# A change to a kernel

A Trainium2 kernel in raw Bass. Each change is traced through the code before it is run; then its result is given, and at the end why.

## The inputs

From the reference program:

~~~python
D_MODEL = 1024
BATCH = 1
SEQ = 1024
DEPTH = 1
N_MLA_HEADS = 4
MLA_NOPE_DIM = 64
MLA_ROPE_DIM = 32
MLA_QK_DIM = MLA_NOPE_DIM + MLA_ROPE_DIM
MLA_V_DIM = 64
MLA_Q_RANK = 384
MLA_KV_RANK = 256
MLA_WIDTH = N_MLA_HEADS * MLA_V_DIM
N_FOX_HEADS = 4
FOX_HEAD_DIM = 64
FOX_WIDTH = N_FOX_HEADS * FOX_HEAD_DIM
FOX_FORGET_BIAS_INIT = 3.0
S5_GROUPS = 16
S5_GROUP_CH = 16
S5_STATE = 64
S5_WIDTH = S5_GROUPS * S5_GROUP_CH
N_BRANCHES = 3
BRANCH_WIDTH = 256
D_FF = 2816
CONV_WIDTH = 3
Q_BLOCK = 128
ROPE_THETA = 10000.0
NORM_EPS = 1e-6
NEG_INF = -1e30
IN_WIDTHS = (MLA_Q_RANK, MLA_KV_RANK, MLA_ROPE_DIM,
             FOX_WIDTH, FOX_WIDTH, FOX_WIDTH, N_FOX_HEADS,
             S5_WIDTH, N_BRANCHES * D_MODEL)
D_IN = sum(IN_WIDTHS)
kernel_name = "hybrid_mla_fox_s5_gated_trunk"
~~~

The reference program's inputs, by name, type and shape:

~~~text
x: float32 [1, 1024, 1024]
positions: int32 [1, 1024]
attn_norm_g: float32 [1, 1024]
w_in: float32 [1, 1024, 4772]
q_lat_norm_g: float32 [1, 384]
w_uq: float32 [1, 384, 4, 96]
kv_lat_norm_g: float32 [1, 256]
w_ukv: float32 [1, 256, 4, 128]
mla_q_norm_g: float32 [1, 96]
mla_k_norm_g: float32 [1, 96]
fox_q_norm_g: float32 [1, 64]
fox_k_norm_g: float32 [1, 64]
fox_f_bias: float32 [1, 4]
s5_lambda_re: float32 [1, 16, 64]
s5_lambda_im: float32 [1, 16, 64]
s5_b_re: float32 [1, 16, 64, 16]
s5_b_im: float32 [1, 16, 64, 16]
s5_c_re: float32 [1, 16, 16, 64]
s5_c_im: float32 [1, 16, 16, 64]
s5_d: float32 [1, 16, 16]
s5_log_step: float32 [1, 16]
s5_w_glu: float32 [1, 256, 256]
s5_b_glu: float32 [1, 256]
w_branch: float32 [1, 3, 256, 1024]
w_out: float32 [1, 1024, 1024]
ffn_norm_g: float32 [1, 1024]
w_up: float32 [1, 1024, 5632]
ffn_conv_w: float32 [1, 3, 5632]
w_down: float32 [1, 2816, 1024]
~~~

## The kernel

This version passes the check below. Parts that the changes do not touch are left out, as marked.

~~~python
from contextlib import ExitStack
import math
import numpy as np
import concourse.bass as bass
from concourse import mybir
F32 = mybir.dt.float32
F32R = mybir.dt.float32r
BF16 = mybir.dt.bfloat16
I32 = mybir.dt.int32
ALU = mybir.AluOpType
ACT = mybir.ActivationFunctionType
AX = mybir.AxisListType
P = 128
T, D, KD = 1024, 1024, 8
TT = T // P
BANK = 512
Q_RANK, KV_RANK = 384, 256
H, NOPE, ROPE = 4, 64, 32
QK = NOPE + ROPE
VD = 64
FH, FD = 4, 64
GR, GC, ST = 16, 16, 64
CH = 8
NCH = T // CH
FF, CONV = 2816, 3
EPS = 1e-6
NEG = -1e30
C_Q, C_KV, C_KR = 0, Q_RANK, Q_RANK + KV_RANK
C_FQ = C_KR + ROPE
C_FK, C_FV = C_FQ + 256, C_FQ + 512
C_F = C_FQ + 768
C_U = C_F + FH
C_G = C_U + 256
RW = 128 * 256
FW = 74 * 256
class Chain:
# ... lines 37 to 41 left out
    def __call__(self, ins):
        ins.then_inc(self.sem, 1)
        self.n += 1
        self.eng.wait_ge(self.sem, self.n if self.base is None else self.base + self.n)
        return ins
class Memory:
    pass
class Programs:
    def __init__(self, scalar, vector, tensor, gpsimd=None, sync=None, done=None):
        self.scalar, self.vector, self.tensor = scalar, vector, tensor
        self.gpsimd, self.sync, self.done = gpsimd, sync, done
def cols(tensor, off, *dims):
    n = math.prod(dims)
    ap = tensor[:, off:off + n]
    if len(dims) == 1:
        return ap
    names = "abcd"[:len(dims)]
    return ap.rearrange(f"p ({' '.join(names)}) -> p {' '.join(names)}",
                        **{k: v for k, v in zip(names[1:], dims[1:])})
def setup(nc, ctx, ins):
    m = Memory()
    m.nc, m.ctx, m.ins = nc, ctx, ins
# ... lines 64 to 69 left out
    m.R = m.sb("split_arena", [P, RW], F32R)
    m.F = m.sb("plain_arena", [P, FW], F32)
# ... lines 72 to 77 left out
    m.g_attn, m.g_ffn = m.colv[:, 132:140], m.colv[:, 140:148]
    m.g_qlat, m.g_kvlat, m.b_glu = m.colv[:, 148:151], m.colv[:, 151:153], m.colv[:, 153:155]
    m.rowg = m.sb("rowg", [P, 2 * QK + 2 * FD + FH])
    m.stat = m.sb("stat", [P, 64])
    m.statb = m.sb("statb", [P, 64])
    m.cidx = m.sb("cidx", [P, P])
    m.ps = ctx.enter_context(nc.psum_tensor("ps", [P, 8, BANK], F32))
# ... lines 85 to 91 stand in the diff
def reuse_semaphores(m):
    with m.nc.Block() as block:
        @block.sync
        def _(sp):
            for s in m.held:
                sp.sem_clear(s)
    m.scope.close()
    m.scope, m.held = m.ctx.enter_context(ExitStack()), []
def f32(ap):
    return ap.bitcast(F32)
class NormAndTurn:
    def __init__(self, m, tag, gain, squares_to, scaled_to):
        self.m, self.gain, self.squares_to, self.scaled_to = m, gain, squares_to, scaled_to
        self.rows = cols(m.F, 0, TT, D)
        self.sq_done, self.ms_done, self.rstd_done, self.scaled, self.turned, self.hi_done, self.done = (
            m.sem(f"{tag}_{n}") for n in ("sq", "ms", "rstd", "scaled", "turned", "hi", "lo"))
        self.ssq, self.rstd, self.expo = m.stat[:, 0:TT], m.stat[:, 8:8 + TT], m.stat[:, 16:16 + TT]
    def square(self, act, i):
        self.m.nc.scalar.activation(self.squares_to(i), self.rows[:, i, :], ACT.Square,
                                    accum_out=self.ssq[:, i:i + 1]).then_inc(self.sq_done, 1)
        act.wait_ge(self.sq_done, i + 1)
    def mean(self, dve, i):
        dve.wait_ge(self.sq_done, i + 1)
        self.m.nc.vector.tensor_scalar(self.ssq[:, i:i + 1], self.ssq[:, i:i + 1], 1.0 / D, EPS, ALU.mult, ALU.add).then_inc(self.ms_done, 1)
# ... lines 116 to 122 left out
    def scale(self, dve, i):
        dve.wait_ge(self.rstd_done, i + 1)
        self.m.nc.vector.tensor_scalar(self.scaled_to[:, i, :], self.rows[:, i, :], self.rstd[:, i:i + 1], None, ALU.mult).then_inc(self.scaled, 1)
    def turn(self, pe, fills):
        for n in fills:
            half, k = divmod(n, KD)
            if k == 0:
                pe.wait_ge(self.scaled, 4 * half + 4)
            if n >= 4:
                pe.wait_ge(self.done, n - 3)
            for j in range(4):
                t = self.m.nc.tensor.transpose(self.m.ps[:, n % 4, j * P:(j + 1) * P],
                                               self.scaled_to[:, 4 * half + j, k * P:(k + 1) * P], self.m.ident[:])
            t.then_inc(self.turned, 1)
    def hi(self, act, fills):
        for n in fills:
            half, k = divmod(n, KD)
            act.wait_ge(self.turned, n + 1)
            self.m.nc.scalar.activation(self.m.h_hi[:, k, half * BANK:(half + 1) * BANK], self.m.ps[:, n % 4, :],
                                        ACT.Copy, scale=self.gain[:, k:k + 1]).then_inc(self.hi_done, 1)
    def lo(self, dve, fills):
        for n in fills:
            half, k = divmod(n, KD)
            cut = slice(half * BANK, (half + 1) * BANK)
            dve.wait_ge(self.hi_done, n + 1)
            self.m.nc.vector.scalar_tensor_tensor(out=self.m.h_lo[:, k, cut], in0=self.m.ps[:, n % 4, :], scalar=self.gain[:, k:k + 1],
                                                  in1=f32(self.m.h_hi[:, k, cut]), op0=ALU.mult, op1=ALU.subtract).then_inc(self.done, 1)
# ... lines 150 to 208 stand in the diff
            m.pool_step.on(pool)
            m.pool_step(nc.gpsimd.memset(m.ident[:], 0.0))
            m.pool_step(nc.gpsimd.affine_select(out=m.ident[:], in_=m.ident[:], compare_op=ALU.not_equal, fill=1.0,
                                                base=0, pattern=[[-1, P]], channel_multiplier=1))
            m.pool_step(nc.gpsimd.tensor_copy(m.identb[:], m.ident[:]))
            m.pool_step(nc.gpsimd.memset(m.maskb[:], 0.0))
            nc.gpsimd.affine_select(out=m.maskb[:], in_=m.maskb[:], compare_op=ALU.is_ge, fill=NEG,
                                    base=0, pattern=[[-1, P]], channel_multiplier=1).then_inc(const, 1)
            pool.wait_ge(const, 1)
            nrm.powers(pool)
            m.gate_fill.gpsimd(pool, 1)
        @block.tensor
        def _(pe):
            pe.wait_ge(const, 1)
            pe.wait_ge(vec_in, 96)
# ... lines 224 to 254 stand in the diff
            act.dma_start(m.vecs[0:44, :].rearrange("f (j c) -> f j c", j=CONV),
                         cw.rearrange("j (f c) -> f j c", c=P)).then_inc(vec_in, 16)
            at = 44
            for v in (m.ins["attn_norm_g"], m.ins["ffn_norm_g"], m.ins["q_lat_norm_g"], m.ins["kv_lat_norm_g"], m.ins["s5_b_glu"]):
# ... lines 259 to 314 stand in the diff
class GateFill:
    PER_HALF = 3 * KD
    def __init__(self, m, plan):
        self.m = m
        self.banks = [banks[i % len(banks)] for units, banks in plan for i in range(2 * units)]
        self.count = len(self.banks) // 2
        at = 2 * KD * T
        self.raw, self.stage = cols(m.F, 17920, KD, P), cols(m.F, 17408, BANK)
        at += 12 * T
        self.w_hi = [cols(m.R, at + 2 * i * T, KD, P) for i in range(2)]
        self.w_lo = [cols(m.R, at + (2 * i + 1) * T, KD, P) for i in range(2)]
        self.w_in, self.hi, self.lo, self.half_mm, self.out, self.stored = (
            m.sem(f"gate_{n}") for n in ("w_in", "hi", "lo", "mm", "out", "stored"))
        self.at = {"pe": 0, "act": 0}
        self.copied = self.split = self.loaded = self.saved = 0
        self.w_src = m.ins["w_in"][0].rearrange("(k p) n -> p k n", p=P)
    def load(self, sp):
        u, self.loaded = self.loaded, self.loaded + 1
        if u < self.count:
            d, n = divmod(u, 3)
            if u:
                sp.wait_ge(self.lo, u)
            sp.dma_start(self.raw, self.w_src[:, :, C_G + n * D + d * P:C_G + n * D + (d + 1) * P]).then_inc(self.w_in, 16)
# ... lines 338 to 346 left out
    def tensor(self, pe, n):
        m, nc = self.m, self.m.nc
        for i in range(self.at["pe"], self.at["pe"] + n):
# ... lines 350 to 352 left out
            if j == 0:
                pe.wait_ge(self.lo, u + 1)
# ... lines 355 to 357 left out
            w = (self.w_hi, self.w_hi, self.w_lo)[which][u % 2]
            src = (m.h_hi, m.h_lo, m.h_hi)[which]
            mm = nc.tensor.matmul(m.ps[:, self.banks[half], :], w[:, k, :], src[:, k, h * BANK:(h + 1) * BANK], start=(j == 0), stop=(j == self.PER_HALF - 1))
            if j == self.PER_HALF - 1:
                mm.then_inc(self.half_mm, 1)
        self.at["pe"] += n
    def scalar(self, act, n):
        m, nc = self.m, self.m.nc
        for i in range(self.at["act"], self.at["act"] + n):
# ... lines 367 to 369 left out
            if self.copied < half:
# ... lines 371 to 373 left out
        self.at["act"] += n
    def split_hi(self, act, u):
        if u < self.count:
# ... lines 377 to 379 left out
            self.m.nc.scalar.activation(self.w_hi[u % 2], self.raw, ACT.Copy).then_inc(self.hi, 1)
    def copy_made(self, act):
        while (self.copied + 1) * self.PER_HALF <= self.at["act"]:
            self.copy_out(act)
    def copy_out(self, act):
        act.wait_ge(self.half_mm, self.copied + 1)
        if self.copied:
            act.wait_ge(self.stored, 16 * self.copied)
        self.m.nc.scalar.activation(self.stage, self.m.ps[:, self.banks[self.copied], :], ACT.Copy).then_inc(self.out, 1)
        self.copied += 1
    def gpsimd(self, pool, n):
        for u in range(self.split, min(self.split + n, self.count)):
            pool.wait_ge(self.hi, u + 1)
            self.m.nc.gpsimd.tensor_tensor(self.w_lo[u % 2], self.raw, f32(self.w_hi[u % 2]), ALU.subtract).then_inc(self.lo, 1)
# ... lines 394 to 403 left out
def attention(m, tag, kd, q_of, k_of, v_of, q_t, k_t, p_buf, pt_buf, branch, ready, fill):
    nc, ps = m.nc, m.ps
    scores, negmax, exped, normed, filled, copied, pv, o_hi, o_lo, rs = (
        m.sem(f"{tag}_{n}") for n in ("scores", "negmax", "exp", "norm", "filled", "copied", "pv", "o_hi", "o_lo", "recip"))
    nmax, rsum, rinv = m.stat[:, 0:2], m.stat[:, 2:4], m.stat[:, 4:6]
    S = [m.ps[:, 0:2, :].rearrange("p b n -> p (b n)"), m.ps[:, 2:4, :].rearrange("p b n -> p (b n)")]
# ... lines 410 to 426 left out
    for what, n in order:
# ... lines 428 to 430 left out
        elif what == "t":
            tiles = n % TT + 1
            fills += [("p", n, a, min(4, tiles - a)) for a in range(0, tiles, 4)]
            t_until[n] = len(fills)
    def tensor(pe):
        ready(pe)
        f = 0
        for what, n in order:
# ... lines 439 to 451 left out
            elif what == "s":
# ... lines 453 to 457 left out
                for a in range(0, keys, BANK):
                    b = min(keys, a + BANK)
                    diag = b == keys
                    mm = nc.tensor.matmul(S[n % 2][:, a:b], q_t[h % nb][0:kd, i * P:(i + 1) * P], k_t[h % nb][0:kd, a:b],
                                          start=True, stop=not diag)
                mm = nc.tensor.matmul(S[n % 2][:, keys - P:keys], m.identb[:], m.maskb[:], start=False, stop=True)
# ... lines 464 to 474 left out
            else:
# ... lines 476 to 479 left out
                rows = slice(64 * (h % 2), 64 * (h % 2) + 64)
                for j in range(i + 1):
                    mm = nc.tensor.matmul(ps[rows, 6, (i % 4) * P:(i % 4 + 1) * P], v_of(h, j),
                                          pt_buf[n % 2][:, j * P:(j + 1) * P], start=(j == 0), stop=(j == i))
                mm.then_inc(pv, 1)
    def out_rows(g):
        h, half = divmod(g, 2)
        rows = slice(64 * (h % 2), 64 * (h % 2) + 64)
        k = 2 * branch + h // 2
        return rows, k, slice(half * BANK, (half + 1) * BANK)
    def scalar(act):
        f = 0
        for what, n in order:
# ... lines 493 to 520 left out
            if what == "v" and n % 4 == 3:
                g = n // 4
                rows, k, cut = out_rows(g)
                act.wait_ge(pv, n + 1)
                nc.scalar.activation(m.br_hi[rows, k, cut], ps[rows, 6, :], ACT.Copy).then_inc(o_hi, 1)
    def vector(dve):
        for what, n in order:
# ... lines 528 to 538 left out
            elif what == "v" and n % 4 == 3:
                g = n // 4
                rows, k, cut = out_rows(g)
# ... lines 542 to 545 left out
def stage_fox(m):
# ... lines 547 to 561 left out
    W0 = 2 * KD * T
    m.br_hi = cols(m.R, W0, 6, T)
    m.br_lo = cols(m.R, W0 + 6 * T, 6, T)
    sq_done, ms_done, rstd_done, const, z_done, e_done, log_done, sum_done, prep = (
# ... lines 566 to 661 left out
def stage_mla(m):
    nc = m.nc
    lat = cols(m.F, 0, TT, 672)
# ... lines 665 to 683 left out
    lat_in, w_in, pos_in, const, pos_t, sq_done, ms_done, rstd_done, ang_done, rope_done, scaled, filled, copied, q_prod, kv_prod, q_out, kv_out, prep = (
# ... lines 685 to 692 left out
    J = GR // 2
# ... lines 694 to 697 left out
    m.s5_rows_in, m.s5_c_in, m.s5_b_in = (m.sem(f"s5_{n}_in") for n in ("rows", "c", "b"))
    with nc.Block() as block:
        @block.sync
        def _(sp):
            sp.dma_start(pos_i.bitcast(I32)[0:TT, :], m.ins["positions"][0].rearrange("(i p) -> i p", p=P)).then_inc(pos_in, 16)
            sp.wait_ge(m.spill, 32)
            sp.dma_start(lat.rearrange("p a b -> p (a b)"), m.scr_lat).then_inc(lat_in, 16)
            sp.dma_start(w_uq, m.ins["w_uq"][0].rearrange("(k p) h d -> p k (h d)", p=P)).then_inc(w_in, 16)
            for r in range(2):
                sp.dma_start(w_ukv[r], m.ins["w_ukv"][0, r * P:(r + 1) * P].rearrange("p h d -> p (h d)")).then_inc(w_in, 16)
            for i, v in enumerate((m.ins["s5_lambda_re"], m.ins["s5_lambda_im"])):
                sp.dma_start(m.s5_rows[i], v[0].rearrange("(j g) p -> j (g p)", g=2)).then_inc(m.s5_rows_in, 16)
            sp.dma_start(m.s5_log_step, m.ins["s5_log_step"][0].rearrange("(j g) -> j g", g=2)).then_inc(m.s5_rows_in, 16)
            for i, v in enumerate((m.ins["s5_c_re"], m.ins["s5_c_im"])):
                vj = v[0].rearrange("(j g) h p -> g j h p", g=2)
                for g in range(2):
                    for j in range(GR // 2):
                        sp.dma_start(m.s5_c[i][j * GC:(j + 1) * GC, g * ST:(g + 1) * ST], vj[g, j]).then_inc(m.s5_c_in, 16)
# ... lines 716 to 732 left out
        def _(act):
# ... lines 734 to 737 left out
            for f in range(10):
# ... lines 739 to 741 left out
                nc.scalar.activation(lat_t[:, r, half * BANK:(half + 1) * BANK], m.ps[:, f % 4, :], ACT.Copy, scale=g).then_inc(copied, 1)
            for t in range(TT):
                act.wait_ge(q_prod, t + 1)
                nc.scalar.activation(q[:, t].rearrange("p h d -> p (h d)"), m.ps[:, t % 4, 0:H * QK], ACT.Copy).then_inc(q_out, 1)
# ... lines 746 to 749 left out
        def _(pe):
# ... lines 751 to 756 left out
            for r in range(5):
                for half in range(2):
                    if f >= 4:
                        pe.wait_ge(copied, f - 3)
                    for j in range(4):
                        tr = nc.tensor.transpose(m.ps[:, f % 4, j * P:(j + 1) * P], lat[:, 4 * half + j, r * P:(r + 1) * P], m.ident[:])
                    tr.then_inc(filled, 1)
                    f += 1
            pe.wait_ge(copied, 10)
            pe.wait_ge(w_in, 48)
            for t in range(TT):
                if t >= 4:
                    pe.wait_ge(q_out, t - 3)
                for r in range(3):
                    mm = nc.tensor.matmul(m.ps[:, t % 4, 0:H * QK], lat_t[:, r, t * P:(t + 1) * P], w_uq[:, r, :], start=(r == 0), stop=(r == 2))
                mm.then_inc(q_prod, 1)
                if t >= 2:
                    pe.wait_ge(kv_out, t - 1)
                for r in range(2):
                    mm = nc.tensor.matmul(m.ps[:, 4 + t % 2, :], lat_t[:, 3 + r, t * P:(t + 1) * P], w_ukv[r], start=(r == 0), stop=(r == 1))
                mm.then_inc(kv_prod, 1)
# ... lines 778 to 780 left out
        def _(dve):
# ... lines 782 to 787 left out
            for n, (a, b) in enumerate(((0, Q_RANK), (Q_RANK, Q_RANK + KV_RANK))):
                part = lsq[:, :, 0:b - a]
                step(V.tensor_tensor(part, lat[:, :, a:b], lat[:, :, a:b], ALU.mult))
                step(V.tensor_reduce(ssq[:, 8 * n:8 * n + 8], part, AX.X, ALU.add))
                ins = V.tensor_scalar(ssq[:, 8 * n:8 * n + 8], ssq[:, 8 * n:8 * n + 8], 1.0 / (b - a), EPS, ALU.mult, ALU.add)
                ins.then_inc(ms_done, 1) if n else step(ins)
# ... lines 794 to 800 left out
            for n, (a, b) in enumerate(((0, Q_RANK), (Q_RANK, Q_RANK + KV_RANK))):
                V.tensor_tensor(lat[:, :, a:b], lat[:, :, a:b], rstd[:, 8 * n:8 * n + 8].unsqueeze(2).to_broadcast([P, TT, b - a]),
                                ALU.mult).then_inc(scaled, 1)
            step(V.tensor_copy(kr, lat[:, :, C_KR:C_KR + ROPE]))
# ... lines 805 to 813 left out
            for n, (a, g) in enumerate(((k, gk), (q, gq))):
# ... lines 815 to 826 left out
                step(V.tensor_tensor(x2, x2, cb, ALU.mult))
                step(V.tensor_tensor(x1, x1, tmp[1], ALU.subtract))
                last = V.tensor_tensor(x2, x2, tmp[0], ALU.add)
                step(last) if n == 0 else last.then_inc(prep, 1)
            att.vector(dve)
def stage_s5(m):
# ... lines 833 to 838 stand in the diff
    b_rep = [cols(m.F, 8704 + i * 1024, J, CH, GC) for i in range(2)]
    w = [cols(m.F, 10752 + i * 1024, J, CH, GC) for i in range(2)]
    w_t = [cols(m.F, 12800 + i * 1024, J, P) for i in range(2)]
    kk = cols(m.F, 14848, GR, CH * GC)
    toep = cols(m.F, 10752, GR, CH * GC)
    tab = [cols(m.F, 8704 + i * 1024, J, NCH) for i in range(2)]
# ... lines 845 to 848 left out
    y = cols(m.F, 12800, CH, GR, GC)
    y_t = cols(m.F, 8704, 2, NCH, CH)
    w_glu = cols(m.F, 0, 2, GR * GC)
    sg = [cols(m.F, 512 + i * BANK, BANK) for i in range(2)]
    at = [16640]
    def small(*dims):
        n = math.prod(dims)
        at[0] += n
        assert at[0] <= 17152
        return cols(m.F, at[0] - n, *dims)
    p9, a9, t9, e9, l_re, l_im = (small(J, 9) for _ in range(6))
    lre, lim, stp, a1, th, tt, ta, q_re, q_im, den = (small(J) for _ in range(10))
    t8, ki, mask16 = m.stat[:, 0:J], m.stat[:, J:J + 9], m.stat[:, 32:32 + GC]
    b, crow = m.s5_b, m.s5_c
    rows = m.s5_rows + [cols(m.F, 14848, P)[0:J]]
    bb = [cols(m.F, 15232 + i * 128, J, GC) for i in range(2)]
    cc = [cols(m.F, 15488 + i * 128, J, GC) for i in range(2)]
# ... lines 866 to 872 stand in the diff
    ps = m.ps
    cidx_keep = m.cidx[:]
    def y_out(f):
        return cols(m.F, 1536 + f * BANK, BANK)
    fill = m.gate_fill
    with nc.Block() as block:
# ... lines 879 to 885 stand in the diff
            for kap in range(CH):
                lag = (CH - 1 - kap) * GC
                r = slice(kap * GC, (kap + 1) * GC)
                sp.dma_start(toep[r, :, lag:], kk[r, :, 0:CH * GC - lag]).then_inc(s["toep_in"], 16)
            fill.sync(sp, S5_SECOND)
            fill.all_stored(sp)
            sp.wait_ge(s["s_rdy"], 1)
            sp.dma_start(w_glu, m.ins["s5_w_glu"][0].rearrange("(k p) n -> p k n", p=P)).then_inc(s["glu_in"], 16)
        @block.gpsimd
        def _(pool):
            nc.gpsimd.iota(ki.bitcast(I32), pattern=[[1, 9]], base=0, channel_multiplier=0).then_inc(s["cst"], 1)
# ... lines 897 to 902 stand in the diff
            A = nc.scalar.activation
            fill.scalar(act, UNIT // 2)
            act.wait_ge(s["row_c"], 3)
            A(stp, stp, ACT.Exp).then_inc(s["exp1"], 1)
            act.wait_ge(s["ang9"], 2)
            A(e9, a9, ACT.Exp).then_inc(s["sc9"], 1)
            A(l_im, p9, ACT.Sin).then_inc(s["sc9"], 1)
            A(l_re, t9, ACT.Sin).then_inc(s["sc9"], 1)
            for f in range(4):
                act.wait_ge(s["u_ps"], f + 1)
                A(u_t[:, 4 * f:4 * f + 4, :].rearrange("p g c -> p (g c)"), ps[:, 2 + f, :], ACT.Copy).then_inc(s["u_cp"], 1)
            fill.scalar(act, S5_FIRST * UNIT - UNIT // 2)
            fill.copy_made(act)
            for f in range(4):
                act.wait_ge(s["w_ps"], f + 1)
                A(w_t[f // 2][:, 4 * (f % 2):4 * (f % 2) + 4, :].rearrange("p j c -> p (j c)"), ps[:, 4 + f, :], ACT.Copy).then_inc(s["w_cp"], 1)
# ... lines 919 to 923 left out
            for f in range(4):
                act.wait_ge(s["y_ps"], f + 1)
                dst = y[:, :, 4 * f:4 * f + 4, :].rearrange("p s g h -> p g s h")
                A(dst, ps[:, 4 + f, :].rearrange("p (g s h) -> p g s h", g=4, s=CH), ACT.Gelu_apprx_tanh).then_inc(s["y_cp"], 1)
            for f in range(4):
# ... lines 929 to 934 left out
                A(m.br_hi[:, 4 + mt, half * BANK:(half + 1) * BANK], y_out(f), ACT.Copy).then_inc(s["g_hi"], 1)
        @block.tensor
        def _(pe):
            I = m.ident
            fill.tensor(pe, UNIT // 2)
            pe.wait_ge(s["step_b"], 1)
            pe.wait_ge(m.s5_rows_in, 48)
            for i in range(3):
                tr = nc.tensor.transpose(ps[:, 7, i * J:(i + 1) * J], rows[i], I[0:J, 0:J])
            tr.then_inc(s["row_t"], 1)
# ... lines 945 to 951 stand in the diff
                    tr.then_inc(s["u_ps"], 1)
            fill.tensor(pe, S5_FIRST * UNIT - UNIT // 2)
            pe.wait_ge(s["u_cp"], 4)
            pe.wait_ge(s["w_rdy"], 1)
            for n in range(2 * J):
                i, j = divmod(n, J)
                tr = nc.tensor.transpose(ps[:, 4 + n // 4, (n % 4) * P:(n % 4 + 1) * P], w[i][:, j].rearrange("p s h -> p (s h)"), I[:])
                if n % 4 == 3:
                    tr.then_inc(s["w_ps"], 1)
            pe.wait_ge(s["u_cp"], 4)
            pe.wait_ge(s["b_rdy"], 1)
            pe.wait_ge(s["w_cp"], 4)
            pe.wait_ge(fill.out, 2 * (FOX_UNITS + MLA_UNITS + S5_FIRST))
            for g in range(GR):
# ... lines 966 to 968 left out
                mm = nc.tensor.matmul(o, b_rep[1][:, j].rearrange("p s h -> p (s h)"), m_im[:, j, g2, 0:8, :].rearrange("p k h -> p (k h)"), start=False, stop=True)
                if g % 4 == 3:
                    mm.then_inc(s["k_ps"], 1)
            for i in range(2):
                for j in range(J):
                    for g2 in range(2):
                        mm = nc.tensor.matmul(ps[g2 * ST:(g2 + 1) * ST, 4 + 2 * i + j // 4, (j % 4) * P:(j % 4 + 1) * P],
                                              w_t[i][:, j, g2 * ST:(g2 + 1) * ST], u_t[:, 2 * j + g2, :], start=True, stop=True)
                mm.then_inc(s["x_ps"], 1)
            pe.wait_ge(s["k_cp"], 4)
            fill.tensor(pe, S5_SECOND * UNIT)
            pe.wait_ge(s["toep_in"], 16 * CH)
            pe.wait_ge(s["s_rdy"], 1)
            for g in range(GR):
# ... lines 983 to 986 left out
                mm = nc.tensor.matmul(o, s_prev[1][:, j, :], m_im[:, j, g2, 1:9, :].rearrange("p k h -> p (k h)"), start=False, stop=True)
                if g % 4 == 3:
                    mm.then_inc(s["y_ps"], 1)
            pe.wait_ge(s["y_cp"], 4)
            pe.wait_ge(fill.out, 6 * KD)
            for f in range(4):
                mt, half = divmod(f, 2)
                for q in range(4):
                    st = 4 * half + q
                    tr = nc.tensor.transpose(ps[:, f, q * P:(q + 1) * P], y[:, st, 8 * mt:8 * mt + 8, :].rearrange("p g h -> p (g h)"), I[:])
# ... lines 997 to 999 left out
            for f in range(4):
                mt, half = divmod(f, 2)
                for k in range(2):
                    rhs = y_t[:, k].rearrange("p c s -> p (c s)")[:, half * BANK:(half + 1) * BANK]
                    mm = nc.tensor.matmul(ps[:, 4 + f, :], w_glu[:, k, mt * P:(mt + 1) * P], rhs, start=(k == 0), stop=(k == 1))
                mm.then_inc(s["g_ps"], 1)
        @block.vector
        def _(dve):
# ... lines 1008 to 1011 left out
            V.tensor_copy(rows[2].rearrange("j (g p) -> j g p", g=2),
                          m.s5_log_step.unsqueeze(2).to_broadcast([J, 2, ST])).then_inc(s["step_b"], 1)
            dve.wait_ge(s["row_t"], 1)
            for i, dst in enumerate((lre, lim, stp)):
                V.tensor_copy(dst, ps[:, 7, i * J:(i + 1) * J]).then_inc(s["row_c"], 1)
            dve.wait_ge(s["row_c"], 3)
            dve.wait_ge(s["row_t"], 2)
            for i in range(2):
                step(V.tensor_copy(cc[i].rearrange("p j h -> p (j h)"), ps[:, 6, i * P:(i + 1) * P]))
            dve.wait_ge(s["cst"], 4)
            step(V.tensor_copy(ki, ki.bitcast(I32)))
            step(V.tensor_copy(cidx_keep, cidx.bitcast(I32)))
            dve.wait_ge(s["exp1"], 1)
# ... lines 1025 to 1030 left out
            reduced(nc, step, p9, e9, t9).then_inc(s["ang9"], 1)
            dve.wait_ge(s["ang9"], 1)
            V.tensor_copy(t8, p9[:, :, 8]).then_inc(s["ang9"], 1)
            dve.wait_ge(s["sc9"], 3)
# ... lines 1035 to 1047 left out
            step(TTo(q_im, q_im, tt, ALU.subtract))
            step(TTo(q_im, q_im, den, ALU.mult))
            dve.wait_ge(m.s5_b_in, 64)
            def cmul(o_re, o_im, xr, xi, yr, yi, t0, t1, neg_im=False):
                step(TTo(t0, xr, yr, ALU.mult))
                step(TTo(t1, xi, yi, ALU.mult))
                step(TTo(o_re, t0, t1, ALU.subtract))
                step(TTo(t0, xr, yi, ALU.mult))
                step(TTo(t1, xi, yr, ALU.mult))
                if neg_im:
                    step(STT(out=o_im, in0=t0, scalar=-1.0, in1=t1, op0=ALU.mult, op1=ALU.subtract))
# ... lines 1059 to 1062 left out
            cmul(bb[0], bb[1], over(q_re, GC), over(q_im, GC), b[0], b[1], pq[0], pq[1])
            nine = [J, 9, GC]
            t0, t1 = cols(m.F, 10752, J, 9, GC), cols(m.F, 11904, J, 9, GC)
# ... lines 1066 to 1069 left out
            for g2 in range(2):
                r = slice(g2 * ST, (g2 + 1) * ST)
                step(TTo(m_re[r, :, g2], t0[r], t1[r], ALU.subtract))
            step(TTo(t0, lr, ci, ALU.mult))
            step(TTo(t1, li, cr, ALU.mult))
            step(TTo(t0, t0, t1, ALU.add))
            for g2 in range(2):
                r = slice(g2 * ST, (g2 + 1) * ST)
                ins = TS(m_im[r, :, g2], t0[r], -1.0, None, ALU.mult)
                step(ins) if g2 == 0 else ins.then_inc(s["b_rdy"], 1)
# ... lines 1080 to 1085 stand in the diff
            step(V.tensor_reduce(mask16, m.ident[:].rearrange("p (a h) -> p h a", h=GC), AX.X, ALU.add))
            dmat = m.vecs[:, 0:GR * GC].rearrange("p (g h) -> p g h", h=GC)
            dve.wait_ge(s["b_rdy"], 1)
            dve.wait_ge(s["d_in"], 16)
            step(TTo(dmat, d_row, mask16.unsqueeze(1).to_broadcast([P, GR, GC]), ALU.mult))
            dve.wait_ge(s["w_ps"], 4)
            V.memset(toep, 0.0).then_inc(s["zero"], 1)
            for f in range(4):
                dve.wait_ge(s["k_ps"], f + 1)
                o = kk[:, 4 * f:4 * f + 4, :]
                src = ps[:, f, :].rearrange("p (g n) -> p g n", g=4)
                step(V.tensor_copy(o[:, :, GC:], src[:, :, GC:]))
                TTo(o[:, :, 0:GC], src[:, :, 0:GC], dmat[:, 4 * f:4 * f + 4, :], ALU.add).then_inc(s["k_cp"], 1)
# ... lines 1099 to 1105 left out
            dve.wait_ge(s["toep_in"], 16 * CH)
# ... lines 1107 to 1112 left out
            step(TTo(z_in[1], z_in[1], tmp, ALU.subtract))
# ... lines 1114 to 1125 left out
            step(TTo(o_re, o_re, tmp[:, :, 0:n1], ALU.subtract))
# ... lines 1127 to 1135 left out
            for f in range(4):
# ... lines 1137 to 1141 left out
                TTo(m.br_lo[:, 4 + mt, cut], y_out(f), f32(m.br_hi[:, 4 + mt, cut]), ALU.subtract).then_inc(s["g_lo"], 1)
# ... lines 1143 to 1146 left out
def looped(eng, first, last, body):
    body(0)
    with eng.Fori(first, last) as i:
        body(i)
def stage_combine_out(m):
    nc, ps = m.nc, m.ps
# ... lines 1153 to 1157 left out
    rows = cols(m.F, 0, TT, D)
    gate = [cols(m.F, i * T, T) for i in range(UNITS)]
    raw = [cols(m.F, 10240 + i * 2 * P, 2, P) for i in range(2)]
# ... lines 1161 to 1167 left out
    w_hi = [cols(m.R, (KD - 1) * T + 2 * i * 2 * P, 2, P) for i in range(2)]
    w_lo = [cols(m.R, (KD - 1) * T + (2 * i + 1) * 2 * P, 2, P) for i in range(2)]
    scaled_to = cols(m.F, TT * D, TT, D)
    nrm = NormAndTurn(m, "ffnn", m.g_ffn, lambda i: scaled_to[:, i, :], scaled_to)
# ... lines 1172 to 1174 left out
    hi_done, lo_done, proj_mm, sig_done, mul_done, add_done, sum_done, mg_hi, mg_lo = (
        m.sem(f"gates_{n}") for n in ("w_hi", "w_lo", "proj", "sigmoid", "mul", "add", "sum", "merged_hi", "merged_lo"))
    wo_hi_done, wo_lo_done, out_mm, x_add, x_in = (m.sem(f"out_{n}") for n in ("w_hi", "w_lo", "mm", "add", "x_in"))
# ... lines 1178 to 1182 left out
    with nc.Block() as block:
        @block.sync
        def _(sp):
            def body(it):
                for u in range(UNITS):
# ... lines 1188 to 1191 left out
                    sp.dma_start(raw[u % 2], branch_src[n][:, :, bass.ds(d * P, P)]).then_inc(w_in[u % 2], 16)
                    if isinstance(it, int) and u == 1:
                        for k in range(2):
                            sp.dma_start(wo_raw[slot[k]], m.ins["w_out"][0, k * P:(k + 1) * P, :]).then_inc(wo_in[k], 16)
            looped(sp, 1, ITERS, body)
            sp.wait_ge(mul_done, ALL)
            sp.dma_start(rows, m.ins["x"][0].rearrange("(i p) d -> p i d", p=P)).then_inc(x_in, 16)
            for k in range(2, KD):
# ... lines 1200 to 1203 left out
                sp.dma_start(wo_raw[slot[k]], m.ins["w_out"][0, k * P:(k + 1) * P, :]).then_inc(wo_in[k], 16)
        @block.scalar
        def _(act):
            def split(it, u):
                if u >= UNITS:
                    it, u = it + 1, u - UNITS
                after(act, w_in[u % 2], (it * (UNITS // 2) + u // 2 + 1) * 16)
                after(act, proj_mm, it * UNITS + u - 1)
                nc.scalar.activation(w_hi[u % 2], raw[u % 2], ACT.Copy).then_inc(hi_done, 1)
# ... lines 1213 to 1242 left out
        def _(dve):
            def split(it, u):
                if u >= UNITS:
                    it, u = it + 1, u - UNITS
                after(dve, hi_done, it * UNITS + u + 1)
                nc.vector.tensor_tensor(w_lo[u % 2], raw[u % 2], f32(w_hi[u % 2]), ALU.subtract).then_inc(lo_done, 1)
# ... lines 1249 to 1303 left out
        def _(pe):
            def body(it):
                for u in range(UNITS):
                    n = u % NB
                    hi, lo = w_hi[u % 2], w_lo[u % 2]
                    after(pe, lo_done, it * UNITS + u + 1)
                    after(pe, mul_done, it * UNITS + u - 1)
                    for k in range(2):
                        for w, src in ((hi, m.br_hi), (hi, m.br_lo), (lo, m.br_hi)):
                            for half in range(2):
                                cut = slice(half * BANK, (half + 1) * BANK)
                                mm = nc.tensor.matmul(proj_ps[u % 2][:, cut], w[:, k, :], src[:, 2 * n + k, cut], start=(k == 0 and w is hi and src is m.br_hi),
# ... lines 1316 to 1318 left out
            def out_product(n, k):
                t, half = divmod(n, 2)
                o, cut = ps[:, n % 8, :], slice(half * BANK, (half + 1) * BANK)
                hi, lo = (a[:, k, t * P:(t + 1) * P] for a in (m.h_hi, m.h_lo))
                nc.tensor.matmul(o, hi, wo_hi[k][:, cut], start=(k == 0), stop=False)
                nc.tensor.matmul(o, hi, wo_lo[k][:, cut], start=False, stop=False)
                mm = nc.tensor.matmul(o, lo, wo_hi[k][:, cut], start=False, stop=(k == KD - 1))
# ... lines 1326 to 1339 left out
def stage_ffn(m):
    nc, ps = m.nc, m.ps
    FT = FF // P
    GROUPS = FT // 2
    rows = cols(m.F, 0, TT, D)
    raw = [cols(m.F, 8192 + i * T, KD, P) for i in range(4)]
# ... lines 1346 to 1348 left out
    W0 = 2 * KD * T
    w_hi = [cols(m.R, W0 + 2 * i * T, KD, P) for i in range(4)]
    w_lo = [cols(m.R, W0 + (2 * i + 1) * T, KD, P) for i in range(4)]
# ... lines 1352 to 1363 left out
    with nc.Block() as block:
# ... lines 1365 to 1382 left out
        def _(act):
            def split(it, n):
                after(act, w_in[n], it * 16 + 16)
                after(act, up_mm, it * 4 + n - 3)
                nc.scalar.activation(w_hi[n], raw[n], ACT.Copy).then_inc(hi_done, 1)
            def body(it, last=False):
                for n in range(4):
# ... lines 1390 to 1394 left out
                    nc.scalar.activation(conv[n % 2], ups[n % 2], ACT.Copy,
                                         scale=m.colv[:, bass.ds(2 * 44 + it * 2 + f + (n % 2) * FT, 1)]).then_inc(scaled, 1)
# ... lines 1397 to 1411 left out
        def _(dve):
            V = nc.vector
            def split(it, n):
                after(dve, hi_done, it * 4 + n + 1)
                V.tensor_tensor(w_lo[n], raw[n], f32(w_hi[n]), ALU.subtract).then_inc(lo_done, 1)
# ... lines 1417 to 1455 left out
        def _(pe):
            def up(it, n):
                after(pe, lo_done, it * 4 + n + 1)
                after(pe, conv_done, it * 4 + n - 1)
                for k in range(KD):
                    for w, src in ((w_hi[n], m.h_hi), (w_hi[n], m.h_lo), (w_lo[n], m.h_hi)):
                        for half in range(2):
                            cut = slice(half * BANK, (half + 1) * BANK)
                            mm = nc.tensor.matmul(ups[n % 2][:, cut], w[:, k, :], src[:, k, cut], start=(k == 0 and w is w_hi[n] and src is m.h_hi),
                                                  stop=(k == KD - 1 and w is w_lo[n]), skip_group_check=True)
                mm.then_inc(up_mm, 1)
            def down(it):
                after(pe, a_lo_done, it * 2 + 2)
                after(pe, d_lo_done, it * 2 + 2)
                for n in range(ND):
# ... lines 1471 to 1473 left out
                    for f in range(2):
                        hi, lo = (a[:, f, t * P:(t + 1) * P] for a in (a_hi, a_lo))
# ... lines 1476 to 1478 left out
                        mm = nc.tensor.matmul(o, lo, d_hi[:, f, cut], start=False, stop=(f == 1))
# ... lines 1480 to 1516 left out
~~~

## The check

Each version is built for the chip and then run in the instruction-level simulator with its race detector on. The run must end, and the outputs must be finite and agree with the reference within bounds. A version can fail by a data race, a semaphore race, a deadlock, NaN or inf, wrong values, a read of memory that it has not written, or a refusal by the build. The simulator fills memory that was never written with NaN and refuses most reads of bytes that still belong to an earlier tile. The race detector takes semaphore waits and drains, with what follows from them, as order. Queue order serves between TensorE's matmuls and transposes, except in the row-tile case below; on another engine it does not order a compute instruction's write after an earlier compute instruction's read, whatever the distance. It also counts as data races, when nothing orders them, two engines on one PSUM bank and 32-partition quadrant, reads included; two matmuls from different row tiles of one tiling mode into one bank and quadrant; and two Pool instructions in which different Q7 cores both read or both write the same 16 partitions, the cores being counted from each operand's start partition. A wait on an engine's compute instruction covers its earlier compute instructions. Most reads of SBUF or PSUM bytes last written under another tensor's name are refused, padding included.

## Change 1, to the kernel above

~~~diff
--- before.py
+++ after.py
@@ -85,7 +85,7 @@
     m.h_hi = cols(m.R, 0, KD, T)
     m.h_lo = cols(m.R, KD * T, KD, T)
     m.dve_step, m.pool_step = (Chain(ctx.enter_context(nc.semaphore(n))) for n in ("dve_step", "pool_step"))
-    m.scr_u = nc.dram_tensor("scr_u", (P, 8 * 256), F32, kind="Internal").ap()
+    m.scr_u = nc.dram_tensor("scr_u", (T, GR * GC), F32, kind="Internal").ap()
     m.scr_gate = nc.dram_tensor("scr_gate", (3 * KD, P, T), F32, kind="Internal").ap()
     m.scr_lat = nc.dram_tensor("scr_lat", (P, TT * 672), F32, kind="Internal").ap()
     return m
@@ -150,59 +150,66 @@
 def stage_load_norm_project(m):
     nc = m.nc
     vec_in, row_in, vec_turned, vec_done, const = (m.sem(n) for n in ("vec_in", "row_in", "vec_turned", "vec_done", "const"))
-    nrm = NormAndTurn(m, "attn", m.g_attn, lambda i: m.ps[:, 6:8, :].rearrange("p a b -> p (a b)"), cols(m.F, 0, TT, D))
+    nrm = NormAndTurn(m, "attn", m.g_attn, lambda i: cols(m.R, 30720, D), cols(m.F, 0, TT, D))
     x_in = [m.sem(f"x_in{i}") for i in range(TT)]
-    chunks = [(0, 192), (192, 192), (C_KV, 288), (C_FQ, 256), (C_FK, 256), (C_FV, 260), (C_U, 256)]
-    NW = 288
+    chunks = [(0, 426), (426, 426), (852, 424), (1276, 424)]
+    NW = 426
+    HALF = KD // 2
     m.lat = cols(m.F, 0, TT, 672)
     m.fqk = cols(m.F, 5376, TT, 512)
     m.fvf = cols(m.F, 5376 + 4096, TT, 260)
-    m.u = cols(m.F, 11552, GR, CH, GC)
-    raw = [cols(m.F, 13600 + i * 4 * NW, 4, NW) for i in range(2)]
+    m.u = cols(m.F, 11552, TT, GR * GC)
+    raw = [cols(m.F, 13600 + i * HALF * NW, HALF, NW) for i in range(2)]
     W0 = 2 * KD * T
-    w_hi = [cols(m.R, W0 + i * 2 * KD * NW, KD, NW) for i in range(2)]
-    w_lo = [cols(m.R, W0 + (2 * i + 1) * KD * NW, KD, NW) for i in range(2)]
+    w_at = (W0 + 2 * KD * NW, W0)
+    w_hi = [cols(m.R, at, KD, NW) for at in w_at]
+    w_lo = [cols(m.R, at + KD * NW, KD, NW) for at in w_at]
     raw_in = [m.sem(f"pw_in{i}") for i in range(2)]
     w_hi_done, w_lo_done, prod, out_act, out_dve = (m.sem(n) for n in ("pw_hi", "pw_lo", "p_prod", "p_act", "p_dve"))
     spill = m.spill = m.sem("spill")
     w_src = m.ins["w_in"][0].rearrange("(k p) n -> p k n", p=P)
-    def dest(c, t):
-        first, n = chunks[c]
-        if first < C_FQ:
-            return m.lat[:, t, first:first + n]
-        if first < C_FV:
-            return m.fqk[:, t, first - C_FQ:first - C_FQ + n]
-        if first == C_FV:
-            return m.fvf[:, t, :]
-        return m.u[:, :, 7 - t, :]
-    def made(n):
-        width = chunks[n // TT][1]
-        src = m.ps[:, 4 + n % 4, 0:width]
-        return src.rearrange("p (g h) -> p g h", h=GC) if chunks[n // TT][0] == C_U else src
+    def pieces(c, t):
+        if c == 0:
+            return [(m.lat[:, t, 0:426], 0, 426)]
+        if c == 1:
+            return [(m.lat[:, t, 426:672], 0, 246), (m.fqk[:, t, 0:180], 246, 180)]
+        if c == 2:
+            return [(m.fqk[:, t, 180:512], 0, 332), (m.fvf[:, t, 0:92], 332, 92)]
+        return [(m.fvf[:, t, 92:260], 0, 168), (m.u[:, t, :], 168, 256)]
     nch = len(chunks)
+    tiles = nch * TT
+    def copied(n):
+        return sum(len(pieces(i // TT, i % TT)) for i in range(n % 2, n + 1, 2))
     m.gate_fill = GateFill(m, GATE_PLAN)
     with nc.Block() as block:
         @block.sync
         def _(sp):
-            for i in range(TT):
+            def weights(c, half):
+                first, n = chunks[c]
+                if c >= 1:
+                    sp.wait_ge(w_lo_done, 2 * (c - 1) + half + 1)
+                sp.dma_start(raw[half][:, :, 0:n], w_src[:, HALF * half:HALF * half + HALF, first:first + n]).then_inc(raw_in[half], 16)
+            for i in range(4):
+                sp.dma_start(nrm.rows[:, i, :], m.ins["x"][0, i * P:(i + 1) * P, :]).then_inc(x_in[i], 16)
+            weights(0, 0)
+            weights(0, 1)
+            for i in range(4, TT):
                 sp.dma_start(nrm.rows[:, i, :], m.ins["x"][0, i * P:(i + 1) * P, :]).then_inc(x_in[i], 16)
             at = 0
             for v in (m.ins["mla_q_norm_g"], m.ins["mla_k_norm_g"], m.ins["fox_q_norm_g"], m.ins["fox_k_norm_g"], m.ins["fox_f_bias"]):
                 n = v.shape[1]
                 sp.dma_start(m.rowg[:, at:at + n], v[0].partition_broadcast(P)).then_inc(row_in, 16)
                 at += n
-            for c, (first, n) in enumerate(chunks):
-                for half in range(2):
-                    if c >= 1:
-                        sp.wait_ge(w_lo_done, 2 * (c - 1) + half + 1)
-                    sp.dma_start(raw[half][:, :, 0:n], w_src[:, 4 * half:4 * half + 4, first:first + n]).then_inc(raw_in[half], 16)
+            for c in range(1, nch):
+                weights(c, 0)
+                weights(c, 1)
             m.gate_fill.load(sp)
-            sp.wait_ge(out_act, 3 * TT // 2)
-            sp.wait_ge(out_dve, 3 * TT // 2)
+            sp.wait_ge(out_act, copied(2 * TT - 2))
+            sp.wait_ge(out_dve, copied(2 * TT - 1))
             sp.dma_start(m.scr_lat, m.lat.rearrange("p a b -> p (a b)")).then_inc(spill, 16)
-            sp.wait_ge(out_act, nch * TT // 2)
-            sp.wait_ge(out_dve, nch * TT // 2)
-            sp.dma_start(m.scr_u, m.u.rearrange("p g s h -> p (g s h)")).then_inc(spill, 16)
+            sp.wait_ge(out_act, copied(tiles - 2))
+            sp.wait_ge(out_dve, copied(tiles - 1))
+            sp.dma_start(m.scr_u.rearrange("(t p) c -> p t c", p=P), m.u).then_inc(spill, 16)
             m.gate_fill.load(sp)
         @block.gpsimd
         def _(pool):
@@ -224,31 +231,41 @@
             for j in range(CONV):
                 nc.tensor.transpose(m.ps[:, 5, j * P:j * P + 44], m.vecs[0:44, j * P:(j + 1) * P], m.ident[0:44, 0:44])
             nc.tensor.transpose(m.ps[:, 5, 3 * P:3 * P + 67], m.vecs[0:67, 0:P], m.ident[0:67, 0:67]).then_inc(vec_turned, 1)
-            nrm.turn(pe, range(KD))
-            pe.wait_ge(nrm.done, KD)
-            n = 0
-            for c, (first, width) in enumerate(chunks):
+            def product(c, t, k, bank):
+                width = chunks[c][1]
+                hi, lo = (a[:, k, t * P:(t + 1) * P] for a in (m.h_hi, m.h_lo))
+                wh, wl = w_hi[c % 2][:, k, 0:width], w_lo[c % 2][:, k, 0:width]
+                o = m.ps[:, bank, 0:width]
+                nc.tensor.matmul(o, hi, wh, start=(k == 0), stop=False)
+                nc.tensor.matmul(o, hi, wl, start=False, stop=False)
+                mm = nc.tensor.matmul(o, lo, wh, start=False, stop=(k == KD - 1))
+                if k == KD - 1:
+                    mm.then_inc(prod, 1)
+            nrm.turn(pe, range(4))
+            for half in range(2):
+                if half:
+                    nrm.turn(pe, range(KD + 4, 2 * KD))
+                for k in range(KD):
+                    pe.wait_ge(nrm.done, half * KD + k + 1)
+                    if half == 0:
+                        if k % HALF == 0:
+                            pe.wait_ge(w_lo_done, k // HALF + 1)
+                        if k == 0:
+                            pe.wait_ge(vec_done, 2)
+                    for j in range(4):
+                        t = 4 * half + j
+                        if half and k == 0:
+                            pe.wait_ge(out_act if t % 2 == 0 else out_dve, copied(t - 4))
+                        product(0, t, k, 4 + j)
+                    if half == 0:
+                        nrm.turn(pe, [k + 4])
+            for c in range(1, nch):
                 pe.wait_ge(w_lo_done, 2 * c + 2)
                 for t in range(TT):
-                    bank = 4 + n % 4
-                    if n < 4:
-                        nrm.turn(pe, range(KD + 2 * n, KD + 2 * n + 2))
-                    elif n == 4:
-                        pe.wait_ge(nrm.done, 2 * KD)
-                    if n >= 4:
-                        pe.wait_ge(out_act if n % 2 == 0 else out_dve, n // 2 - 1)
+                    n = c * TT + t
+                    pe.wait_ge(out_act if n % 2 == 0 else out_dve, copied(n - 4))
                     for k in range(KD):
-                        if first == C_U:
-                            hi, lo = (a[:, k, :].rearrange("p (c s) -> p c s", s=8)[:, :, t] for a in (m.h_hi, m.h_lo))
-                        else:
-                            hi, lo = (a[:, k, t * P:(t + 1) * P] for a in (m.h_hi, m.h_lo))
-                        wh, wl = w_hi[c % 2][:, k, 0:width], w_lo[c % 2][:, k, 0:width]
-                        o = m.ps[:, bank, 0:width]
-                        nc.tensor.matmul(o, hi, wh, start=(k == 0), stop=False)
-                        nc.tensor.matmul(o, hi, wl, start=False, stop=False)
-                        mm = nc.tensor.matmul(o, lo, wh, start=False, stop=(k == KD - 1))
-                    mm.then_inc(prod, 1)
-                    n += 1
+                        product(c, t, k, 4 + n % 4)
         @block.scalar
         def _(act):
             cw = m.ins["ffn_conv_w"][0]
@@ -259,56 +276,71 @@
                 n = v.shape[1] // P
                 act.dma_start(m.vecs[at:at + n, 0:P], v[0].rearrange("(r c) -> r c", c=P)).then_inc(vec_in, 16)
                 at += n
-            for i in range(TT):
-                act.wait_ge(x_in[i], 16)
-                nrm.square(act, i)
-            act.wait_ge(vec_done, 2)
-            nrm.hi(act, range(KD))
             def split(c, half):
                 n = chunks[c][1]
                 act.wait_ge(raw_in[half], 16 * (c + 1))
                 if c >= 2:
                     act.wait_ge(prod, (c - 1) * TT)
-                nc.scalar.activation(w_hi[c % 2][:, 4 * half:4 * half + 4, 0:n], raw[half][:, :, 0:n], ACT.Copy).then_inc(w_hi_done, 1)
-            split(0, 0), split(0, 1)
-            for n in range(nch * TT):
-                if n < 4:
-                    nrm.hi(act, range(KD + 2 * n, KD + 2 * n + 2))
-                elif n == 4:
-                    split(1, 0), split(1, 1)
+                nc.scalar.activation(w_hi[c % 2][:, HALF * half:HALF * half + HALF, 0:n], raw[half][:, :, 0:n], ACT.Copy).then_inc(w_hi_done, 1)
+            for i in range(4):
+                act.wait_ge(x_in[i], 16)
+                nrm.square(act, i)
+            act.wait_ge(vec_done, 2)
+            nrm.hi(act, range(2))
+            split(0, 0)
+            nrm.hi(act, range(2, 4))
+            split(0, 1)
+            nrm.hi(act, range(4, KD))
+            for i in range(4, TT):
+                act.wait_ge(x_in[i], 16)
+                nrm.square(act, i)
+            nrm.hi(act, range(KD, KD + 4))
+            split(1, 0), split(1, 1)
+            for n in range(tiles):
+                if n == 4:
+                    nrm.hi(act, range(KD + 4, 2 * KD))
                 if n % 2 == 0:
                     act.wait_ge(prod, n + 1)
-                    nc.scalar.activation(dest(n // TT, n % TT), made(n), ACT.Copy).then_inc(out_act, 1)
+                    for to, first, width in pieces(n // TT, n % TT):
+                        nc.scalar.activation(to, m.ps[:, 4 + n % 4, first:first + width], ACT.Copy).then_inc(out_act, 1)
                 if n % TT == TT - 1 and n // TT + 2 < nch:
                     split(n // TT + 2, 0), split(n // TT + 2, 1)
             m.gate_fill.split_hi(act, 0)
         @block.vector
         def _(dve):
-            nrm.mean(dve, 0)
-            for i in range(TT):
-                if i + 1 < TT:
-                    nrm.mean(dve, i + 1)
-                nrm.scale(dve, i)
+            def split(c, half):
+                n = chunks[c][1]
+                dve.wait_ge(w_hi_done, 2 * c + half + 1)
+                hi = w_hi[c % 2][:, HALF * half:HALF * half + HALF, 0:n]
+                nc.vector.tensor_tensor(w_lo[c % 2][:, HALF * half:HALF * half + HALF, 0:n], raw[half][:, :, 0:n], f32(hi),
+                                        ALU.subtract).then_inc(w_lo_done, 1)
+            def norms(first, last):
+                nrm.mean(dve, first)
+                for i in range(first, last):
+                    if i + 1 < last:
+                        nrm.mean(dve, i + 1)
+                    nrm.scale(dve, i)
+            norms(0, 2)
             dve.wait_ge(vec_turned, 1)
             nc.vector.tensor_copy(m.conv_w, m.ps[:, 5, 0:3 * P].rearrange("p (j c) -> p j c", j=CONV)[:, :, 0:44]).then_inc(vec_done, 1)
             nc.vector.tensor_copy(m.colv[:, 132:155], m.ps[:, 5, 3 * P + 44:3 * P + 67]).then_inc(vec_done, 1)
+            norms(2, 4)
             dve.wait_ge(vec_done, 2)
-            nrm.lo(dve, range(KD))
-            def split(c, half):
-                n = chunks[c][1]
-                dve.wait_ge(w_hi_done, 2 * c + half + 1)
-                hi = w_hi[c % 2][:, 4 * half:4 * half + 4, 0:n]
-                nc.vector.tensor_tensor(w_lo[c % 2][:, 4 * half:4 * half + 4, 0:n], raw[half][:, :, 0:n], f32(hi),
-                                        ALU.subtract).then_inc(w_lo_done, 1)
-            split(0, 0), split(0, 1)
-            for n in range(nch * TT):
-                if n < 4:
-                    nrm.lo(dve, range(KD + 2 * n, KD + 2 * n + 2))
-                elif n == 4:
-                    split(1, 0), split(1, 1)
+            nrm.lo(dve, range(2))
+            split(0, 0)
+            nrm.lo(dve, range(2, 4))
+            split(0, 1)
+            nrm.lo(dve, range(4, KD))
+            norms(4, TT)
+            nrm.lo(dve, range(KD, KD + 4))
+            split(1, 0), split(1, 1)
+            for n in range(tiles):
+                if n == 4:
+                    nrm.lo(dve, range(KD + 4, 2 * KD))
                 if n % 2 == 1:
                     dve.wait_ge(prod, n + 1)
-                    nc.vector.tensor_copy(dest(n // TT, n % TT), made(n)).then_inc(out_dve, 1)
+                    for to, first, width in pieces(n // TT, n % TT):
+                        nc.vector.tensor_copy(to, m.ps[:, 4 + n % 4, first:first + width]).then_inc(out_dve, 1)
                 if n % TT == TT - 1 and n // TT + 2 < nch:
                     split(n // TT + 2, 0), split(n // TT + 2, 1)
             dve.wait_ge(row_in, 80)
@@ -833,6 +865,7 @@
     nc = m.nc
     J = GR // 2
     u = cols(m.F, 0, GR, CH, GC)
+    u_steps = cols(m.F, 8704, CH, GR, GC)
     u_t = cols(m.F, 2048, GR, NCH)
     m_re = cols(m.F, 4096, J, 2, 9, GC)
     m_im = cols(m.F, 6400, J, 2, 9, GC)
@@ -866,7 +899,7 @@
     d_row = cols(m.F, 15744, GR, GC)
     cidx = cols(m.F, 16000, NCH)
     pq = [cols(m.F, 16128 + i * 128, J, GC) for i in range(4)]
-    names = ("u_in", "d_in", "step_b", "row_t", "row_c", "exp1", "cst", "ang9", "sc9", "w_rdy", "b_rdy", "w_ps",
+    names = ("u_in", "u_sorted", "d_in", "step_b", "row_t", "row_c", "exp1", "cst", "ang9", "sc9", "w_rdy", "b_rdy", "w_ps",
              "w_cp", "u_ps", "u_cp", "k_ps", "k_cp", "toep_in", "x_ps", "tab_a", "tab_s", "s_rdy", "y_ps", "y_cp", "yt_ps", "yt_cp",
              "zero", "glu_in", "g_ps", "g_sg", "g_y", "g_hi", "g_lo", "cidx", "rho")
     s = {n: m.sem(f"s5_{n}") for n in names}
@@ -879,7 +912,9 @@
         @block.sync
         def _(sp):
             sp.dma_start(d_row.rearrange("p g h -> p (g h)"), m.ins["s5_d"][0].rearrange("g h -> (g h)").partition_broadcast(P)).then_inc(s["d_in"], 16)
-            sp.dma_start(u.rearrange("p g s h -> p (g s h)"), m.scr_u).then_inc(s["u_in"], 16)
+            by_step = m.scr_u.rearrange("(c s) w -> c s w", s=CH)
+            for st in range(CH):
+                sp.dma_start(u_steps[:, CH - 1 - st].rearrange("p g h -> p (g h)"), by_step[:, st, :]).then_inc(s["u_in"], 16)
             fill.sync(sp, S5_FIRST)
             sp.wait_ge(s["k_cp"], 4)
             sp.wait_ge(s["zero"], 1)
@@ -897,6 +932,8 @@
             nc.gpsimd.iota(cidx.bitcast(I32), pattern=[[1, NCH]], base=0, channel_multiplier=0).then_inc(s["cst"], 1)
             nc.gpsimd.memset(m_re.rearrange("p a b c d -> p (a b c d)"), 0.0).then_inc(s["cst"], 1)
             nc.gpsimd.memset(m_im.rearrange("p a b c d -> p (a b c d)"), 0.0).then_inc(s["cst"], 1)
+            pool.wait_ge(s["u_in"], 16 * CH)
+            nc.gpsimd.tensor_copy(u, u_steps.rearrange("p s g h -> p g s h")).then_inc(s["u_sorted"], 1)
             fill.gpsimd(pool, S5_UNITS - 1)
         @block.scalar
         def _(act):
@@ -945,7 +982,7 @@
             pe.wait_ge(m.s5_c_in, 16 * 4 * J)
             nc.tensor.transpose(ps[:, 6, 0:P], crow[0], I[:])
             nc.tensor.transpose(ps[:, 6, P:2 * P], crow[1], I[:]).then_inc(s["row_t"], 1)
-            pe.wait_ge(s["u_in"], 16)
+            pe.wait_ge(s["u_sorted"], 1)
             for g in range(GR):
                 tr = nc.tensor.transpose(ps[:, 2 + g // 4, (g % 4) * P:(g % 4 + 1) * P], u[:, g].rearrange("p s h -> p (s h)"), I[:])
                 if g % 4 == 3:
@@ -1080,6 +1117,7 @@
             four = [P, J, CH, GC]
             lr, li = (a[:, :, 0:CH].unsqueeze(3).to_broadcast(four) for a in (l_re, l_im))
             br, bi = (a.unsqueeze(2).to_broadcast(four) for a in bb)
+            dve.wait_ge(s["u_sorted"], 1)
             cmul(w[0], w[1], lr, li, br, bi, b_rep[0], b_rep[1])
             step(V.tensor_copy(b_rep[0], br))
             V.tensor_copy(b_rep[1], bi).then_inc(s["w_rdy"], 1)
~~~

### Trace

1. Hunks in order.
   - `scr_u` becomes DRAM (T, 256).
   - Stage 1: squares go to R 30720. Four chunks with NW=426, a new `u` layout, moved `w_hi`/`w_lo`, `pieces` and `copied`. SP, PE, ACT and DVE are reordered over `x_in`, `raw_in`, `w_lo_done`, `prod`, `out_act`, `out_dve` and banks 0–7.
   - S5: `u_steps` at F 8704, a new semaphore `u_sorted`, eight `u_in` DMAs, a Pool copy, and waits on PE and DVE.

2. Do the chunks cover the columns? C_FQ=672, C_F=1440, C_U=1444, C_G=1700, and 426+426+424+424=1700. c1 is lat 246 + fqk 180. c2 is fqk 332 + fvf 92. c3 is fvf 168 + u 256. Every target meets the next exactly. The width of 426 fp32 is 1704 bytes, inside a 2048-byte bank.

3. R arena, 32768 columns, KD*NW=3408. `w_hi[0]` is 23200–26608, `w_lo[0]` 26608–30016, `w_hi[1]` 16384–19792, `w_lo[1]` 19792–23200. Squares take 30720–31744, apart from all of these. The gate's `w_hi[0]` is 28672–29696 and its `w_lo[0]` 29696–30720, both over the projection's `w_lo[0]`. Can `split_hi(act, 0)` overwrite live weights? Chunk 2 is the last user and ends at prod 24; ACT has waited `prod` 31 at n=30. Pool follows through `self.hi`. The swapped `w_at` makes this safe.

4. F arena, 18944 columns. lat 0–5376, fqk 5376–9472, fvf 9472–11552, u 11552–13600, raw 13600–15304 and 15304–17008, gate stage 17408. Nothing live overlaps except the x rows, 0–8192. The copy for n=0 writes 0–426 and n=3 writes 2016–2442, in rows 0–2. Fills 0–7 read those and are issued before the k=7 products, so `prod` covers them. n=6 writes 4032–4458, touching row 4; its product follows `nrm.turn(pe, range(KD + 4, 2 * KD))`, so all reads are finished. fqk is first written in chunk 1, later still.

5. Start-up for deadlock. PE turns 0–3 after scaled 4. DVE `norms(0, 2)` and `norms(2, 4)` need squares 1–4 from ACT, which come before ACT's `vec_done` wait. The body of `powers` is left out. Its results were already consumed one row at a time by `scale`, so waiting for row i alone is consistent; the printed lines show no more.
   PE at k=0 waits done 1, w_lo_done 1 and vec_done 2. ACT does hi 0, 1 and split(0,0); DVE does lo 0, 1 and its split. Both need only turned 2. The k=0 product in bank 5 comes after both vector copies out of it.
   Turn 7 is issued at k=3 with done 4. At k=4 PE waits done 5 and w_lo_done 2, then turn 8 waits scaled 8. `norms(4, TT)` follows lo 4–7, which needs turned 8, already issued. ACT squares 4–7 likewise follow hi 4–7. No cycle.

6. Half 1: turns 12–15 wait done 9–12, which DVE gives before split(1,*). That split needs w_hi_done 4. ACT's side needs raw_in 32, which SP loads after w_lo_done 1 and 2. At k=0, t=4 waits copied(0)=1 on ACT and t=5 copied(1)=1 on DVE; t=6 and t=7 wait 2. ACT copies n=0 and 2 before hi 12–15, and DVE copies n=1 and 3 before lo 12–15. k=4 then waits done 13, which is reachable. prod reaches 8 in t order.

7. Accumulation: four groups are interleaved, one each in banks 4–7, and transposes stay in banks 0–3. The `first_mm` zero region is one bank by the Trainium skill's PSUM page, so no group loses its bits. Each bank is restarted only after its reader's count.

8. Steady state: n=8 waits copied(4)=3, and ACT's pieces for 0, 2, 4 are three. n=12 waits copied(8)=4+2-1: four even tiles of chunk 0, plus two pieces for n=8, is 6. The "4+2-1" was a slip; 6 is the sum, and ACT has made 6 increments there. n=31 waits copied(27) on DVE: 4+8+8+4=24, likewise exact. SP's lat spill waits 12 on each side and its u spill 28 on each, matching all pieces.

9. Weight reuse: split(2,*) runs at n=7 after prod 8, with the DVE half behind w_hi_done. split(3,*) runs at n=15 after prod 16. Raw reloads wait the matching `w_lo_done`, so each `raw_in` has only one load in flight.

10. Squares: ACT writes F32R scratch with an F32 `accum_out`. Successive writes are separated by the `sq_done` wait. The scratch is never read, and F32R outputs from ACTIVATE already exist in `hi`. The accumulator stays F32 in `stat`.

11. Token order. Stage 1's u[p,t] is token 128t+p, stored to row 128t+p. S5 reads row 8c+st into u_steps[c, 7-st]. Formerly h was taken at stride 8, with step t stored at 7-t. The Pool copy turns (s,g,h) into (g,s,h), so the values match the old layout.

12. `u_in` is waited at 16*8=128, the full count, so DMA completion order is irrelevant. The Pool copy is SBUF to SBUF with three free dims, all partitions from 0, so each core stays on its own partitions. PE waits `u_sorted`. Pool's wait depends only on SP DMAs issued before any SP wait in this block; gate splitting follows it, with no cycle.

13. `u_steps` 8704–10752 is exactly `b_rep`. DVE's first printed use of that space is `cmul(w[0]...)`, now behind `u_sorted`; tab and y_t come later. Could `m.s5_b`, `m.s5_c` or `m.s5_rows`, prefetched in MLA, lie there? Their placement is left out (694 to 697), so it cannot be settled. The w scratch at 10752 is outside it. The scr_u read is behind SP's `spill` wait of 32 in MLA, assuming MLA runs first.

14. Weighing: no certain fault appears. The riskiest new access is the DMA into `u_steps` over `b_rep`, closed on the printed side by `dve.wait_ge(s["u_sorted"], 1)`. In stage 1 it is early lat copies over x rows, closed by the turns preceding the products. What remains is the hidden placement of the S5 prefetch buffers. The forecast is a pass.

Verdict before the run: it passes the check (chance of passing: 82 in 100).

### Result

The version passed the check. It also gave the right result on a Trainium2 chip.

## Why change 1 passed

A near version failed with a data race:

~~~text
PsumBankConflict: PSUM bank conflict (core 0): Activation WRITE(ps) and the earlier PE WRITE(ps) both use PSUM bank 6, partitions 0-31, and nothing orders them: the earlier instruction is PE instruction #93 and engine Activation is only synchronized with PE instructions through #84.
Prior Instruction I-234 :  PE Matmult out=[dt.float32@ps_set+3072:[[4096, 128], [1, 426]]] in=[dt.float32r@split_arena_set+24904:[[32768, 128], [1, 426]], dt.float32r@split_arena_set+12544:[[32768, 128], [1, 128]]] start_tensor_calc=False stop_tensor_calc=False tile_size=(128, 128) tile_position=(0, 0) 
[cut]
~~~

From that version to this one:

~~~diff
--- before.py
+++ after.py
@@ -151,5 +151,5 @@
     nc = m.nc
     vec_in, row_in, vec_turned, vec_done, const = (m.sem(n) for n in ("vec_in", "row_in", "vec_turned", "vec_done", "const"))
-    nrm = NormAndTurn(m, "attn", m.g_attn, lambda i: m.ps[:, 6:8, :].rearrange("p a b -> p (a b)"), cols(m.F, 0, TT, D))
+    nrm = NormAndTurn(m, "attn", m.g_attn, lambda i: cols(m.R, 30720, D), cols(m.F, 0, TT, D))
     x_in = [m.sem(f"x_in{i}") for i in range(TT)]
     chunks = [(0, 426), (426, 426), (852, 424), (1276, 424)]
@@ -253,5 +253,4 @@
                         if k == 0:
                             pe.wait_ge(vec_done, 2)
-                            pe.wait_ge(nrm.sq_done, 4)
                     for j in range(4):
                         t = 4 * half + j
~~~

The easiest break was the late squares. Change 1 starts chunk 0 products for token tiles 0–3 in banks 4–7, one k at a time, while ACT still has rows 4–7 to square after `nrm.hi(act, range(4, KD))`. The line that keeps this safe is `lambda i: cols(m.R, 30720, D)`. It sends the squares to SBUF columns 30720–31744, clear of the projection weights, which end at 30016.

The near version still sent them to `m.ps[:, 6:8, :]`. Its added `pe.wait_ge(nrm.sq_done, 4)` covered only squares 0–3. The message names a PE write at ps+3072, which is bank 6. Weight offset 24904 = 23200 + 4·426, and 12544 = 8192 + 4·1024 + 256, so this is the `lo` by `wh` matmul of t=2, k=4. The Activation write is likely the square of row 4, ordered with PE only through #84.

The rule is in the message and on the PSUM page: two engines on one bank and quadrant must be ordered.

The kernel before the change used the same banks safely. ACT made all eight squares before `nrm.hi(act, range(KD))`, and PE waited `nrm.done, KD` before any product.

The near version on a chip: not run.

The trace in hindsight. Steps 3, 7 and 10 together hold the deciding facts: squares at R 30720–31744, product groups open in banks 4–7, scratch never read. None says that squares 4–7 run while those banks are open, and step 14 ranks `u_steps` as riskiest instead. Step 3 also omits that 30720 is the gate's `w_hi[1]`; stage 1 splits only unit 0, so it is safe.

The one false figure is step 8's "copied(8)=4+2-1", which gives 5; four single pieces plus two make 6, as that step then corrects. The counts 3, 24, 12 and 28 recount correctly.

Step 5 leaned on the left-out body of `powers`, and step 13 on the unprinted placement of `m.s5_b`, `m.s5_c` and `m.s5_rows`. The pass shows no fault from either.

To carry over. When a change starts matmuls before a norm stage has finished, check every PSUM bank that the norm still uses as throwaway output, and count whether the semaphore wait covers all of those writes or only the first half.
